# A change to a kernel

A Trainium2 kernel in Tile. Each change is traced through the code before it is run; then its result is given, and at the end why.

## The inputs

From the reference program:

~~~python
D_MODEL = 1024
BATCH = 1
SEQ = 512
DEPTH = 2
DEC_BATCH = 1
DEC_SEQ = 512
PAST_LEN = 128
PLE_DIM = 256
GRID_W = 64
N_BRANCH = 4
BRANCH_W = D_MODEL // 2
RET_HEADS = 4
RET_QK = BRANCH_W // (2 * RET_HEADS)
RET_V = BRANCH_W // RET_HEADS
RET_CHUNK = 128
ROPE_BASE = 10000.0
NAT_HEADS = 8
NAT_HD = BRANCH_W // NAT_HEADS
NAT_WIN_ROWS = 8
NAT_WIN_COLS = 16
LRU_BLOCKS = 8
LRU_BW = BRANCH_W // LRU_BLOCKS
LRU_CONV = 4
LRU_C = 8.0
HGRN_HEADS = 4
HGRN_DK = BRANCH_W // HGRN_HEADS
HGRN_DV = BRANCH_W // HGRN_HEADS
HGRN_CHUNK = 32
EPS = 1e-6
IN_SPLIT_SIZES = (
    RET_HEADS * RET_QK, RET_HEADS * RET_QK, RET_HEADS * RET_V, BRANCH_W,
    BRANCH_W, BRANCH_W, BRANCH_W, BRANCH_W,
    BRANCH_W, BRANCH_W,
    HGRN_HEADS * HGRN_DK, HGRN_HEADS * HGRN_DK, HGRN_HEADS * HGRN_DK,
    HGRN_HEADS * HGRN_DV, BRANCH_W,
)
W_IN = sum(IN_SPLIT_SIZES)
IN_SPLIT_POINTS = tuple(int(c) for c in np.cumsum(IN_SPLIT_SIZES)[:-1])
F32 = jnp.float32
~~~

The reference program's inputs, by name, type and shape:

~~~text
x_prompt: float32 [1, 512, 1024]
x_sample: float32 [1, 512, 1024]
p_prompt: float32 [2, 1, 512, 256]
p_sample: float32 [2, 1, 512, 256]
norm_mix: float32 [2, 1024]
w_in: float32 [2, 1024, 7168]
ret_decay_logit: float32 [2, 2, 4]
nat_rpb: float32 [2, 8, 15, 31]
lru_conv_w: float32 [2, 4, 512]
lru_conv_b: float32 [2, 512]
lru_wa: float32 [2, 2, 8, 64, 64]
lru_ba: float32 [2, 2, 512]
lru_wx: float32 [2, 2, 8, 64, 64]
lru_bx: float32 [2, 2, 512]
lru_lambda: float32 [2, 2, 512]
hgrn_lb_logits: float32 [2, 2, 512]
hgrn_norm: float32 [2, 512]
w_branch: float32 [2, 4, 512, 1024]
w_merge: float32 [2, 4, 1024, 1024]
w_out: float32 [2, 1024, 1024]
ple_norm: float32 [2, 1024]
w_ple_gate: float32 [2, 1024, 1024]
w_ple_proj: float32 [2, 256, 1024]
final_norm: float32 [1024]
~~~

## The kernel

This version passes the check below. Parts that the changes do not touch are left out, as marked.

~~~python
import itertools
from contextlib import ExitStack
import numpy as np
import concourse.bass as bass
import concourse.tile as tile
from concourse import bacc, mybir
from concourse.bass_utils import run_bass_kernel_spmd
F32 = mybir.dt.float32
F32R = mybir.dt.float32r
U8 = mybir.dt.uint8
AF = mybir.ActivationFunctionType
ALU = mybir.AluOpType
# ... lines 13 to 15 left out
P = 128
T = 512
DM = 1024
KD = 8
DEPTH = 2
EPS = 1e-6
END = object()
SPLIT = np.cumsum([0, 256, 256, 512, 512, 512, 512, 512, 512, 512, 512, 512, 512, 512, 512, 512])
(C_RQ, C_RK, C_RV, C_RG, C_NQ, C_NK, C_NV, C_NG, C_LX, C_LG, C_HQ, C_HFF, C_HFB, C_HI, C_HG) = [
    int(c) for c in SPLIT[:-1]]
# ... lines 26 to 30 left out
        for base in (C_HQ, C_HFF, C_HFB, C_HG):
# ... lines 32 to 34 left out
    for base, n in ((C_RQ, 2), (C_RK, 2), (C_RG, 4)):
# ... lines 36 to 62 left out
VOFF = {}
# ... lines 64 to 75 left out
class Trunk:
    def __init__(self, ctx, tc, io, order, dbg=None):
        self.tc = tc
        self.nc = tc.nc
        self.io = io
        self.order = order
        self.dbg = dbg or {}
        self.sb = ctx.enter_context(tc.tile_pool(name="sb", bufs=1))
# ... lines 84 to 92 stand in the diff
        return self.sb.tile([P, 4, T], dt, tag="b8", name=name, bufs=5)
    def m2(self, name):
        return self.sb.tile([P, T], F32, tag="m2", name=name, bufs=8)
    def tiny(self, name, w=4):
        return self.sb.tile([P, w], F32, tag=f"tiny{w}", name=name, bufs=6)
    def mm(self, name):
        return self.ps.tile([P, T], F32, tag="mm", name=name, bufs=4)
    def co(self, name):
        return self.ps.tile([P, T], F32, tag="co", name=name, bufs=4)
    @staticmethod
    def view(t, off, dims):
        ap = t[:] if not isinstance(t, bass.AP) else t
        return bass.AP(ap.tensor, ap.offset + off, [list(ap.ap[0])] + [list(d) for d in dims])
    def setup(self):
        nc, sb, io = self.nc, self.sb, self.io
# ... lines 108 to 112 left out
        self.ident = const("ident", [P, P], io["ident"])
# ... lines 114 to 116 left out
        self.lvl = sb.tile([P, 5, P], U8, tag="lvl", name="lvl")
# ... lines 118 to 122 left out
        V = nc.vector
        vec = self.vec
        def keep(name, w):
            return sb.tile([P, w], F32, tag=name, name=name)
# ... lines 127 to 129 left out
        V.tensor_scalar(out=ax, in0=x, scalar1=-1.0, scalar2=None, op0=ALU.mult)
        V.tensor_tensor(out=ax, in0=ax, in1=x, op=ALU.max)
# ... lines 132 to 136 left out
        V.tensor_scalar(out=q, in0=u, scalar1=2.0 / 17.0, scalar2=None, op0=ALU.mult)
        for n in range(7, 0, -1):
            V.scalar_tensor_tensor(out=q, in0=q, scalar=2.0 / (2 * n + 1), in1=u, op0=ALU.add, op1=ALU.mult)
        V.scalar_tensor_tensor(out=q, in0=q, scalar=2.0, in1=s, op0=ALU.add, op1=ALU.mult)
        V.tensor_scalar(out=sp, in0=x, scalar1=-1.0, scalar2=0.0, op0=ALU.mult, op1=ALU.max)
        V.tensor_add(sp, sp, q)
        self.cA = keep("cA", 16)
        V.tensor_scalar(out=self.cA, in0=sp[:, 0:16], scalar1=-4.0, scalar2=None, op0=ALU.mult)
        self.lgam = keep("lgam", 16)
        V.tensor_scalar(out=self.lgam, in0=sp[:, 16:32], scalar1=-1.0, scalar2=None, op0=ALU.mult)
        lo = VOFF["lb"]
        a0, a1 = vec[:, lo:lo + 8], vec[:, lo + 8:lo + 16]
        mx, e0, e1, rs, lb = keep("lb_m", 8), keep("lb_e0", 8), keep("lb_e1", 8), keep("lb_r", 8), keep("lb_v", 16)
        V.tensor_tensor(out=mx, in0=a0, in1=a1, op=ALU.max)
# ... lines 151 to 162 left out
        V.tensor_scalar(out=self.fa, in0=lb, scalar1=-0.5, scalar2=0.5, op0=ALU.mult, op1=ALU.add)
        V.tensor_scalar(out=self.fb, in0=lb, scalar1=0.5, scalar2=0.5, op0=ALU.mult, op1=ALU.add)
        V.tensor_scalar(out=self.ka, in0=self.fa, scalar1=0.5, scalar2=None, op0=ALU.mult)
        V.tensor_scalar(out=self.nka, in0=self.fa, scalar1=-0.5, scalar2=None, op0=ALU.mult)
# ... lines 167 to 173 left out
        self.R = [sb.tile([P, 4], F32, tag=f"R{g}", name=f"R{g}") for g in range(2)]
        self.bd = sb.tile([P, 16, 64], F32, tag="bd", name="bd")
    def vcol(self, name, l, i):
        o = (VOFF[name] if l is None else VOFF[(name, l)]) + i
        return self.vec[:, o:o + 1]
    def split(self, src, hi, lo, scale=1.0):
        nc = self.nc
        nc.scalar.activation(hi, src, AF.Copy, scale=scale)
# ... lines 182 to 186 left out
    def weights(self, l, unit):
        nc, sb = self.nc, self.sb
        i = UIDX[unit]
        raw = sb.tile([P, DM], F32, tag="wr", name=f"wr{i}", bufs=3)
        nc.sync.dma_start(out=raw, in_=self.io["wu"][l, i])
        hi = sb.tile([P, DM], F32R, tag="wh", name=f"wh{i}", bufs=2)
        lo = sb.tile([P, DM], F32R, tag="wl", name=f"wl{i}", bufs=2)
        self.split(raw, hi[:], lo[:])
        return hi, lo
    def mm3(self, out, wh, wl, xh, xl, start, stop):
        t = self.nc.tensor
        t.matmul(out, lhsT=wh, rhs=xh, start=start, stop=False)
        t.matmul(out, lhsT=wh, rhs=xl, start=False, stop=False)
        t.matmul(out, lhsT=wl, rhs=xh, start=False, stop=stop)
    def ztile(self, l, unit, xh=None, xl=None):
        wh, wl = self.weights(l, unit)
        ps = self.mm("z")
        for k in range(KD):
# ... lines 205 to 210 stand in the diff
        for q in range(4):
            wh, wl = self.weights(l, ("v", base, q))
            for kk in range(2):
                k = 2 * q + kk
                w = slice(512 * kk, 512 * kk + 512)
# ... lines 216 to 223 stand in the diff
        out["V"] = V
        yield
    def rcol(self, sq, n, r):
        nc = self.nc
        c1 = self.co("ss")
        for c in range(4):
            nc.tensor.matmul(c1[:, c:c + 1], lhsT=sq[:, 128 * c:128 * c + 128], rhs=self.ones, start=True, stop=True)
        ms = self.tiny("ms")
        nc.vector.tensor_scalar(out=ms, in0=c1[:, 0:4], scalar1=1.0 / n, scalar2=EPS, op0=ALU.mult, op1=ALU.add)
        nc.gpsimd.tensor_tensor(out=r, in0=ms, in1=self.mhalf, op=ALU.pow)
    def rrow(self, r):
        c2 = self.co("rr")
        for c in range(4):
            self.nc.tensor.matmul(c2[:, 128 * c:128 * c + 128], lhsT=r[:, c:c + 1].to_broadcast([P, P]),
                                  rhs=self.ident, start=True, stop=True)
        return c2
    def rinv(self, sq, n):
        r = self.tiny("rt")
        self.rcol(sq, n, r)
        return self.rrow(r)
    def sumsq(self, acc, x, first, eng=None):
        nc = self.nc
        if first:
            nc.scalar.activation(acc, x, AF.Square)
        else:
# ... lines 249 to 262 stand in the diff
        t = self.s2("ot")
        if gain is None:
# ... lines 265 to 273 stand in the diff
        return b
    def x_src(self, g, l, m):
        return self.io["xT"][g, m] if l == 0 else self.x1[g][m]
    def norm_input(self, g, eng=None):
        acc = self.s2("acc")
        for m in range(8):
            x = self.s2("xin")
            self.nc.sync.dma_start(out=x, in_=self.io["xT"][g, m])
            self.sumsq(acc, x, m == 0, eng)
            yield
        self.rcol(acc, DM, self.R[g])
        yield
    def make_h(self, g, l):
        nc = self.nc
        r = self.rrow(self.R[g])
        for k in range(KD):
            x = self.s2("xh")
            nc.sync.dma_start(out=x, in_=self.x_src(g, l, k))
            nc.vector.scalar_tensor_tensor(out=x, in0=x, scalar=self.vcol("mix", l, k), in1=r, op0=ALU.mult,
                                           op1=ALU.mult)
            self.split(x, self.hh[:, k], self.hl[:, k])
# ... lines 295 to 306 stand in the diff
            nc.vector.tensor_scalar(out=f[:, i], in0=th, scalar1=self.fa[:, c:c + 1], scalar2=self.fb[:, c:c + 1],
                                    op0=ALU.mult, op1=ALU.add)
            nc.vector.tensor_scalar(out=K[:, 1 - i], in0=th, scalar1=self.nka[:, c:c + 1],
                                    scalar2=self.ka[:, c:c + 1], op0=ALU.mult, op1=ALU.add)
            if i == 0:
                Q = self.k4("Q")
# ... lines 313 to 370 stand in the diff
                    d = c % 2
# ... lines 372 to 397 stand in the diff
                                            in1=view(tprev, 1, [[nblk, 2], [2, np_]]), op=ALU.mult)
# ... lines 399 to 413 stand in the diff
        cs = self.k4("cs")
        nc.sync.dma_start(out=cs[:, 0], in_=self.io["cos"])
        nc.sync.dma_start(out=cs[:, 1], in_=self.io["sin"])
# ... lines 417 to 423 stand in the diff
            sw = self.k4("sw")
            for b in range(4):
                nc.sync.dma_start(out=sw[32 * b:32 * b + 32], in_=raw[32 * (b ^ 1):32 * (b ^ 1) + 32])
            for i in range(2):
                nc.vector.tensor_mul(raw[:, i], raw[:, i], cs[:, 0])
                nc.gpsimd.tensor_mul(sw[:, i], sw[:, i], cs[:, 1])
                nc.vector.tensor_add(raw[:, i], raw[:, i], sw[:, i])
            out[nm] = raw
            yield
    def a_core(self, l, st, out):
        V, q, k = st["V"], st["q"], st["k"]
        dist = self.flat("dist", 896)
        self.nc.sync.dma_start(out=dist, in_=self.io["dist"])
        for n in range(4):
            yield from self.a_head(l, n, V, q, k, dist, out)
    def a_head(self, l, n, V, q, k, dist, out):
        nc = self.nc
        band = self.flat("band", 896)
        c0, c1 = 8 * l + n, 8 * l + 4 + n
        nc.vector.tensor_scalar(out=band, in0=dist, scalar1=self.lgam[:, c0:c0 + 1], scalar2=None, op0=ALU.mult)
        nc.vector.scalar_tensor_tensor(out=band, in0=dist, scalar=self.sp[:, 16 + c1:17 + c1], in1=band,
                                       op0=ALU.mult, op1=ALU.min)
        nc.scalar.activation(band, band, AF.Exp)
        nc.gpsimd.tensor_add(band[:, 384:512], band[:, 384:512], self.ident)
        yield
        S = self.b8("S")
        p0 = 64 * (n % 2)
        kt, qt = k[p0:p0 + 64, n // 2], q[p0:p0 + 64, n // 2]
        for c in range(4):
# ... lines 453 to 467 stand in the diff
        V = out["V"]
        vs = self.dr.tile([8, 64, T], F32, tag="vs", name="vs", bufs=2)
        nc.sync.dma_start(out=vs[:].rearrange("(c a) b f -> (a b) c f", a=2), in_=V)
        vsrc = []
        for b, ks in enumerate((0, 8, 24, 32)):
            if b % 2 == 0:
                t = self.b8("vb")
            for hf in range(2):
                nc.sync.dma_start(out=t[:, 2 * (b % 2) + hf], in_=vs[4 * hf:4 * hf + 4, ks:ks + 32, :])
            vsrc.append([t[:, 2 * (b % 2)], t[:, 2 * (b % 2) + 1]])
        out["v"] = vsrc
        for nm, base, scale in (("q", C_NQ, 0.125), ("k", C_NK, 1.0)):
            out[nm] = []
# ... lines 481 to 487 stand in the diff
                                         z[:].rearrange("p (r b i) -> p r b i", b=4, i=16), AF.Copy, scale=scale)
                else:
                    nc.scalar.activation(d, z, AF.Copy, scale=scale)
                yield
    def b_soft(self, l, h, q, k):
        nc = self.nc
        run = self.s2("run")
        nc.sync.dma_start(out=run[:, 0:489], in_=bass.AP(self.io["rpb"].tensor, (8 * l + h) * 945,
                                                         [[63, 8], [1, 16], [1, 489]]))
        bm = self.k4("bm")[:].rearrange("p a (b t) -> p (a b) t", t=256)
# ... lines 498 to 501 left out
        p0 = 64 * (h % 2)
        qh = q[h // 4][p0:p0 + 64, (h // 2) % 2]
        kh = k[h // 4][p0:p0 + 64, (h // 2) % 2].rearrange("p (r c) -> p r c", c=64)
        S = self.k4("S")
        Sv = S[:].rearrange("p a (b t) -> p (a b) t", t=256)
        for pr in range(2):
            ps = self.co("bs")
            for i in range(2):
                b = 2 * pr + i
                ks = (0, 8, 24, 32)[b]
                nc.tensor.matmul(ps[:, 256 * i:256 * i + 256], lhsT=qh[:, 128 * b:128 * b + 128],
                                 rhs=kh[:, :, ks:ks + 32], start=True, stop=True)
            nc.vector.tensor_tensor(out=S[:, pr], in0=ps, in1=bm[:, pr:pr + 2].rearrange("p a t -> p (a t)"),
                                    op=ALU.add)
        nm, sm = self.tiny("nm"), self.tiny("sm")
        nc.vector.tensor_reduce(out=nm, in_=Sv, axis=AX.X, op=ALU.max, negate=True)
        for b in range(4):
            nc.scalar.activation(Sv[:, b], Sv[:, b], AF.Exp, bias=nm[:, b:b + 1], accum_out=sm[:, b:b + 1])
        nc.vector.reciprocal(sm, sm)
# ... lines 521 to 550 stand in the diff
                                in1=gate[:].rearrange("p (r b i) -> p r b i", b=4, i=16), op=ALU.mult)
        out.append(self.out_pair(t, f"b{pair}"))
# ... lines 553 to 575 stand in the diff
                                    op1=ALU.add)
            for w, a, b in ((0, 2, 512), (1, 1, 512), (3, 0, 511)):
                nc.vector.scalar_tensor_tensor(out=x[:, a:b], in0=z[:, a + w - 2:b + w - 2], scalar=cw(w),
                                               in1=x[:, a:b], op0=ALU.mult, op1=ALU.add)
            yield
        out["X"] = X
    def c_tile(self, l, t, X, out):
        nc = self.nc
        xc = X[:, t]
        u, a, ix = self.k4("cu"), self.k4("ca"), self.k4("ci")
        for d in range(2):
            c = 4 * d + t
            pq = []
            for gt in range(2):
                ps = self.co("cg")
                for b in range(2):
                    r = slice(64 * b, 64 * b + 64)
                    nc.tensor.matmul(ps[r], lhsT=self.bd[r, 8 * d + 4 * gt + t], rhs=xc[r], start=True, stop=True,
                                     tile_position=(64 * b, 64 * b))
                pq.append(ps)
            tr, ti = self.s2("tr"), self.s2("ti")
# ... lines 597 to 601 left out
            nc.scalar.activation(u[:, d], a[:, d], AF.Square)
            nc.vector.scalar_tensor_tensor(out=u[:, d], in0=u[:, d], scalar=1.0, in1=tr, op0=ALU.add, op1=ALU.mult)
            nc.vector.scalar_tensor_tensor(out=ix[:, d], in0=ti, scalar=1.0, in1=xc, op0=ALU.add, op1=ALU.mult)
# ... lines 605 to 611 stand in the diff
        nc.vector.tensor_tensor_scan(out=hb[:, ::-1], data0=a[:, 1, ::-1], data1=ix[:, 1, ::-1], initial=0.0,
                                     op0=ALU.mult, op1=ALU.add)
        nc.gpsimd.tensor_add(hf, hf, hb)
        nc.vector.tensor_mul(hf, hf, gate)
        out.append(self.out_pair(hf, f"c{t}"))
        yield
    def merge(self, l, j, bo, first, last):
        nc = self.nc
        for mp in range(4):
            wh, wl = self.weights(l, ("br", j, mp))
            pj = []
            for i in range(2):
                ps = self.mm("bp")
                for k in range(4):
# ... lines 626 to 635 stand in the diff
                    self.mg[m] = self.m2("mg")
                    dst = self.mg[m]
                else:
                    dst = self.s2("mt")
                nc.vector.scalar_tensor_tensor(out=dst, in0=th, scalar=1.0, in1=pj[i], op0=ALU.add, op1=ALU.mult)
                if not first:
                    nc.gpsimd.tensor_add(self.mg[m], self.mg[m], dst)
                if last:
                    t = self.k4("mhl", F32R)
                    self.split(self.mg[m], t[:, 0], t[:, 1], 0.5)
                    self.mhl[m] = t
                yield
    def w_out(self, g, l, out):
        nc = self.nc
        xh, xl = [t[:, 0] for t in self.mhl], [t[:, 1] for t in self.mhl]
# ... lines 651 to 657 stand in the diff
            nc.vector.tensor_add(x, z, xo)
            out["x"].append(x)
            if m % 4 == 0:
                hi, lo = self.b8("h2h", F32R), self.b8("h2l", F32R)
            hi_, lo_ = hi[:, m % 4], lo[:, m % 4]
            gain = self.vcol("ple", l, m)
            nc.scalar.activation(hi_, x, AF.Copy, scale=gain)
            nc.vector.scalar_tensor_tensor(out=lo_, in0=x, scalar=gain, in1=hi_.bitcast(F32), op0=ALU.mult,
                                           op1=ALU.subtract)
            out["h"].append((hi_, lo_))
            self.sumsq(acc, x, m == 0)
            yield
    def ple(self, g, l, st):
        nc = self.nc
        xs = st["x"]
        pl = []
        for k in range(2):
            pt = self.s2("pin")
# ... lines 676 to 680 left out
        for i in range(2):
            wh, wl = self.weights(l, ("pp", i))
            for m in range(4):
                ps = self.mm("pp")
                for k in range(2):
                    c = slice(256 * m + 128 * k, 256 * m + 128 * k + 128)
                    self.mm3(ps, wh[:, c], wl[:, c], pl[k][:, 0], pl[k][:, 1], k == 0, k == 1)
                if m % 2 == 0:
                    t = self.k4("ppo")
# ... lines 690 to 700 stand in the diff
            nc.vector.scalar_tensor_tensor(out=th, in0=th, scalar=1.0, in1=pp[m], op0=ALU.add, op1=ALU.mult)
            nc.vector.scalar_tensor_tensor(out=xs[m], in0=th, scalar=0.5, in1=xs[m], op0=ALU.mult, op1=ALU.add)
            self.sumsq(acc, xs[m], m == 0)
            if l < DEPTH - 1:
# ... lines 705 to 717 stand in the diff
    def show(self, name, bo):
        if name in self.dbg:
            for n in range(4):
# ... lines 721 to 788 stand in the diff
    if u[0] == "v":
        return w["w_in"][l][256 * u[2]:256 * u[2] + 256, u[1]:u[1] + 512].reshape(2, 128, 512).transpose(1, 0, 2)
    if u[0] == "br":
# ... lines 792 to 794 left out
    src = {"mg": lambda: w["w_merge"][l, u[1]], "wo": lambda: w["w_out"][l], "pg": lambda: w["w_ple_gate"][l]}[u[0]]()
    return src[:, 128 * u[-1]:128 * u[-1] + 128].reshape(8, 128, 128).transpose(1, 0, 2)
def _arrays(w):
# ... lines 798 to 838 left out
    for b, ks in ((0, 0), (1, 8), (3, 32)):
        ws = np.clip(16 * b + i - 8, 0, 48)
        cm.append(np.where((ks + j >= ws) & (ks + j < ws + 16), 0.0, -1e30))
    a["cmask"] = np.stack(cm, axis=1).astype(f)
    return {k: np.ascontiguousarray(v) for k, v in a.items()}
def build(nc, arrays, order=((0, 0), (1, 0), (0, 1), (1, 1)), dbg=()):
    io = {k: nc.dram_tensor(k, v.shape, mybir.dt.from_np(v.dtype), kind="ExternalInput").ap()
          for k, v in arrays.items()}
    io["yT"] = nc.dram_tensor("yT", (2, 8, P, T), F32, kind="ExternalOutput").ap()
# ... lines 848 to 854 stand in the diff
    nc = bacc.Bacc("TRN2", target_bir_lowering=False, num_devices=1)
    build(nc, arrays)
    r = run_bass_kernel_spmd(nc, [arrays], core_ids=[0])
    y = r.results[0]["yT"].reshape(2, DM, T)
    return (np.ascontiguousarray(y[0].T)[None], np.ascontiguousarray(y[1].T)[None])
~~~

## The check

Each version is built for the chip and then run in the instruction-level simulator with its race detector on. The run must end, and the outputs must be finite and agree with the reference within bounds. A version can fail by a data race, a semaphore race, a deadlock, NaN or inf, wrong values, a read of memory that it has not written, or a refusal by the build. The simulator fills memory that was never written with NaN and refuses most reads of bytes that still belong to an earlier tile. Tile gives a tile its slot at its first write; tiles of one tag take their slots in the order in which the code first writes them, while other ready work may be reordered; a deadlock over slots is found when the kernel is built.

## Change 1, to the kernel above

~~~diff
--- before.py
+++ after.py
@@ -84,9 +84,9 @@
         self.ps = ctx.enter_context(tc.tile_pool(name="ps", bufs=1, space=PSUM))
         self.dr = ctx.enter_context(tc.tile_pool(name="dr", bufs=1, space=DRAM))
     def s2(self, name):
-        return self.sb.tile([P, T], F32, tag="s2", name=name, bufs=9)
+        return self.sb.tile([P, T], F32, tag="s2", name=name, bufs=11)
     def k4(self, name, dt=F32):
-        return self.sb.tile([P, 2, T], dt, tag="k4", name=name, bufs=16)
+        return self.sb.tile([P, 2, T], dt, tag="k4", name=name, bufs=15)
     def flat(self, name, w):
         return self.k4(name)[:].rearrange("p a t -> p (a t)")[:, 0:w]
     def b8(self, name, dt=F32):
@@ -205,6 +205,8 @@
             h, lo = (self.hh[:, k], self.hl[:, k]) if xh is None else (xh[k], xl[k])
             c = slice(128 * k, 128 * k + 128)
             self.mm3(ps, wh[:, c], wl[:, c], h, lo, k == 0, k == KD - 1)
+            if k == KD // 2 - 1:
+                yield
         return ps
     def vproj(self, l, base, out):
         ps = [self.mm(f"v{c}") for c in range(4)]
@@ -216,8 +218,8 @@
                 for c in range(4):
                     t = slice(128 * c, 128 * c + 128)
                     self.mm3(ps[c], self.hh[:, k, t], self.hl[:, k, t], wh[:, w], wl[:, w], k == 0, k == KD - 1)
-            if q < 3:
-                yield
+                if k < KD - 1:
+                    yield
         V = self.b8("V")
         for c in range(4):
             self.nc.scalar.activation(V[:, c], ps[c], AF.Copy)
@@ -249,14 +251,21 @@
             s = self.s2("sq")
             nc.scalar.activation(s, x, AF.Square)
             (eng or nc.gpsimd).tensor_tensor(out=acc, in0=acc, in1=s, op=ALU.add)
-    def silu2(self, ps, name):
-        nc = self.nc
+    def whole(self, gen):
+        try:
+            while True:
+                next(gen)
+        except StopIteration as e:
+            return e.value
+    def silu2(self, l, unit, name):
+        nc = self.nc
+        ps = self.whole(self.ztile(l, unit))
         th = self.s2("th")
         nc.scalar.activation(th, ps, AF.Tanh, scale=0.5)
         g = self.s2(name)
         nc.vector.scalar_tensor_tensor(out=g, in0=th, scalar=1.0, in1=ps, op0=ALU.add, op1=ALU.mult)
         return g
-    def finish_head(self, o, gate, gain, name):
+    def finish_head(self, o, gate, gain, name, out):
         nc = self.nc
         sq = self.s2("osq")
         nc.scalar.activation(sq, o, AF.Square)
@@ -265,9 +274,13 @@
             nc.vector.tensor_mul(t, o, gate)
         else:
             nc.vector.scalar_tensor_tensor(out=t, in0=o, scalar=gain, in1=gate, op0=ALU.mult, op1=ALU.mult)
-        r = self.rinv(sq, 128)
-        nc.vector.tensor_mul(t, t, r)
-        return self.out_pair(t, name)
+        yield
+        r = self.tiny("rt")
+        self.rcol(sq, 128, r)
+        yield
+        nc.vector.tensor_mul(t, t, self.rrow(r))
+        out.append(self.out_pair(t, name))
+        yield
     def out_pair(self, t, name):
         b = self.k4("bo" + name, F32R)
         self.split(t, b[:, 0], b[:, 1], 0.5)
@@ -295,12 +308,12 @@
             yield
     def d_proj(self, l, n, out):
         nc = self.nc
-        q = self.silu2(self.ztile(l, ("z", C_HQ + 128 * n)), "q2")
+        q = self.silu2(l, ("z", C_HQ + 128 * n), "q2")
         yield
         f = self.k4("f")
         K = self.k4("K")
         for i, base in ((1, C_HFF), (0, C_HFB)):
-            z = self.ztile(l, ("z", base + 128 * n))
+            z = yield from self.ztile(l, ("z", base + 128 * n))
             th = self.s2("th")
             nc.scalar.activation(th, z, AF.Tanh, scale=0.5)
             c = 8 * l + 4 * (1 - i) + n
@@ -313,58 +326,49 @@
                 nc.vector.tensor_tensor(out=Q, in0=f, in1=q[:].unsqueeze(1).to_broadcast([P, 2, T]), op=ALU.mult)
                 ks = self.s2("ks")
                 nc.gpsimd.tensor_add(ks, K[:, 0], K[:, 1])
-                by = self.co("by")
-                self.d_low(by, 0, lambda o: ks[:, o:o + 32], lambda o: q[:, o:o + 32])
-            yield
-        out.append((Q, f, K, by))
+                kc = self.d_hat(K, 1)
+            yield
+        out.append((Q, f, K, q, ks, kc))
+    def hat(self, t, m, b0, size):
+        return self.view(t, b0, [[2 * m, size // (2 * m)], [T + m, 2], [1, m]])
+    def d_hat(self, K, m):
+        kc = self.s2("kc")
+        self.nc.scalar.activation(self.view(kc, 0, [[2 * m, T // (2 * m)], [m, 2], [1, m]]), self.hat(K, m, 0, T),
+                                  AF.Copy)
+        return kc
     def d_low(self, bank, col, kf, qf):
         for b in range(16):
             r0 = 32 * (b % 4)
             self.nc.tensor.matmul(bank[r0:r0 + 32, col + 32 * (b // 4):col + 32 * (b // 4) + 32], lhsT=kf(32 * b),
                                   rhs=qf(32 * b), start=True, stop=True, tile_position=(0, r0))
     def d_core(self, l, n, st, V, out):
-        Q, f, K, by = st
+        Q, f, K, q, ks, kc = st[n]
         nc = self.nc
         view = self.view
         tp = self.k4("tp")
         AT = self.b8("AT")
-        bx = self.co("bx")
+        ac = self.sb.tile([P, P], F32, tag="ac", name="ac", bufs=2)
         tprev, nblk, toff = view(f, 0, [[1, 2 * T]]), T, 0
-        def hat(t, m, b0, size):
-            return view(t, b0, [[2 * m, size // (2 * m)], [T + m, 2], [1, m]])
+        bank = self.co("by")
+        self.d_low(bank, 0, lambda o: ks[:, o:o + 32], lambda o: q[:, o:o + 32])
         m = 1
         while m <= 256:
-            if m <= 64:
-                kc = self.s2("kc")
-                nc.scalar.activation(view(kc, 0, [[2 * m, T // (2 * m)], [m, 2], [1, m]]), hat(K, m, 0, T), AF.Copy)
-            kh = lambda size: (lambda o: kc[:, o:o + size])
-            qh = lambda size: (lambda o: hat(Q, m, o, size))
+            if m == 8:
+                bank = self.co("bx")
             if m <= 16:
-                bank, col = {1: (by, 128), 2: (by, 256), 4: (by, 384), 8: (bx, 0), 16: (bx, 128)}[m]
-                self.d_low(bank, col, kh(32), qh(32))
+                self.d_low(bank, {1: 128, 2: 256, 4: 384, 8: 0, 16: 128}[m], lambda o: kc[:, o:o + 32],
+                           lambda o: self.hat(Q, m, o, 32))
             elif m == 32:
                 for b in range(8):
                     r0 = 64 * (b % 2)
                     c0 = 256 + 64 * (b // 2)
-                    nc.tensor.matmul(bx[r0:r0 + 64, c0:c0 + 64], lhsT=kh(64)(64 * b), rhs=qh(64)(64 * b), start=True,
-                                     stop=True, tile_position=(0, r0))
+                    nc.tensor.matmul(bank[r0:r0 + 64, c0:c0 + 64], lhsT=kc[:, 64 * b:64 * b + 64],
+                                     rhs=self.hat(Q, m, 64 * b, 64), start=True, stop=True, tile_position=(0, r0))
             elif m == 64:
                 c64 = self.co("c64")
                 for c in range(4):
-                    nc.tensor.matmul(c64[:, 128 * c:128 * c + 128], lhsT=kh(128)(128 * c), rhs=qh(128)(128 * c),
-                                     start=True, stop=True)
-                nc.scalar.activation(view(AT, 0, [[T + 128, 4], [1, 128]]), c64, AF.Copy)
-                nc.scalar.activation(view(AT[0:64], 0, [[T + 128, 4], [1, 64]]),
-                                     bx[0:64, 256:512].rearrange("p (c t) -> p c t", t=64), AF.Copy)
-                nc.scalar.activation(view(AT[64:128], 64, [[T + 128, 4], [1, 64]]),
-                                     bx[64:128, 256:512].rearrange("p (c t) -> p c t", t=64), AF.Copy)
-                ac = self.s2("ac")[:, 0:P]
-                nc.scalar.activation(ac, by[:, 0:128], AF.Copy)
-                for i, (bank, col) in enumerate(((by, 128), (by, 256), (by, 384), (bx, 0), (bx, 128))):
-                    nc.vector.copy_predicated(ac, self.lvl[:, i], bank[:, col:col + 128])
-                for r in range(4):
-                    nc.scalar.activation(view(AT[32 * r:32 * r + 32], 32 * r, [[T + 128, 4], [1, 32]]),
-                                         ac[32 * r:32 * r + 32].rearrange("p (c t) -> p c t", t=32), AF.Copy)
+                    nc.tensor.matmul(c64[:, 128 * c:128 * c + 128], lhsT=kc[:, 128 * c:128 * c + 128],
+                                     rhs=self.hat(Q, m, 128 * c, 128), start=True, stop=True)
             elif m == 128:
                 c128 = self.co("c128")
                 for c in range(4):
@@ -372,26 +376,25 @@
                     o = c ^ 1
                     nc.tensor.matmul(c128[:, 128 * c:128 * c + 128], lhsT=K[:, d, 128 * c:128 * c + 128],
                                      rhs=Q[:, 1 - d, 128 * o:128 * o + 128], start=True, stop=True)
-                nc.scalar.activation(view(AT, 128, [[2 * T + 256, 2], [T - 128, 2], [1, 128]]),
-                                     c128[:].rearrange("p (a b t) -> p a b t", b=2, t=128), AF.Copy)
             else:
+                c256 = [self.co("c256") for _ in range(2)]
                 for half in range(2):
-                    cb = self.co("c256")
                     for i in range(2):
                         c = 2 * half + i
-                        nc.tensor.matmul(cb[:, 256 * i:256 * i + 256], lhsT=K[:, half, 128 * c:128 * c + 128],
+                        nc.tensor.matmul(c256[half][:, 256 * i:256 * i + 256],
+                                         lhsT=K[:, half, 128 * c:128 * c + 128],
                                          rhs=Q[:, 1 - half, 256 * (1 - half):256 * (1 - half) + 256], start=True,
                                          stop=True)
-                    nc.scalar.activation(AT[:, 2 * half:2 * half + 2, 256 * (1 - half):256 * (1 - half) + 256],
-                                         cb[:].rearrange("p (a t) -> p a t", t=256), AF.Copy)
             if m < 256:
                 np_ = nblk // 2
                 full = [[T + m, 2], [2 * m, np_], [1, m]]
                 qv, kv = view(Q, 0, full), view(K, 0, full)
                 tq = view(tprev, 1, [[nblk - 1, 2], [2, np_], [0, m]])
                 tk = view(tprev, nblk + 1, [[-(nblk + 1), 2], [2, np_], [0, m]])
+                nc.gpsimd.tensor_tensor(out=kv, in0=kv, in1=tk, op=ALU.mult)
                 nc.vector.tensor_tensor(out=qv, in0=qv, in1=tq, op=ALU.mult)
-                nc.gpsimd.tensor_tensor(out=kv, in0=kv, in1=tk, op=ALU.mult)
+                if m < 64:
+                    kc = self.d_hat(K, 2 * m)
                 if m < 128:
                     tn = view(tp, toff, [[np_, 2], [1, np_]])
                     nc.vector.tensor_tensor(out=tn, in0=view(tprev, 0, [[nblk, 2], [2, np_]]),
@@ -399,15 +402,41 @@
                     tprev = view(tp, toff, [[1, 2 * np_]])
                     toff += 2 * np_
                     nblk = np_
+            if m == 4:
+                nc.scalar.activation(ac, bank[:, 0:128], AF.Copy)
+                for i in range(3):
+                    nc.vector.copy_predicated(ac, self.lvl[:, i], bank[:, 128 * i + 128:128 * i + 256])
+            elif m == 32:
+                for i in range(2):
+                    nc.vector.copy_predicated(ac, self.lvl[:, 3 + i], bank[:, 128 * i:128 * i + 128])
+                for r in range(2):
+                    p = slice(64 * r, 64 * r + 64)
+                    nc.scalar.activation(view(AT[p], 64 * r, [[T + 128, 4], [1, 64]]),
+                                         bank[p, 256:512].rearrange("p (c t) -> p c t", t=64), AF.Copy)
+                for r in range(4):
+                    p = slice(32 * r, 32 * r + 32)
+                    nc.scalar.activation(view(AT[p], 32 * r, [[T + 128, 4], [1, 32]]),
+                                         ac[p].rearrange("p (c t) -> p c t", t=32), AF.Copy)
+            elif m == 64:
+                for r in range(2):
+                    p = slice(64 * r, 64 * r + 64)
+                    nc.scalar.activation(view(AT[p], 64 - 64 * r, [[T + 128, 4], [1, 64]]),
+                                         view(c64[p], 64 - 64 * r, [[128, 4], [1, 64]]), AF.Copy)
+            elif m == 128:
+                nc.scalar.activation(view(AT, 128, [[2 * T + 256, 2], [T - 128, 2], [1, 128]]),
+                                     c128[:].rearrange("p (a b t) -> p a b t", b=2, t=128), AF.Copy)
+            elif m == 256:
+                for half in range(2):
+                    nc.scalar.activation(AT[:, 2 * half:2 * half + 2, 256 * (1 - half):256 * (1 - half) + 256],
+                                         c256[half][:].rearrange("p (a t) -> p a t", t=256), AF.Copy)
             m *= 2
             yield
-        gate = self.silu2(self.ztile(l, ("z", C_HG + 128 * n)), "G")
+        gate = self.silu2(l, ("z", C_HG + 128 * n), "G")
         yield
         o = self.co("do")
         for c in range(4):
             nc.tensor.matmul(o, lhsT=V[:, c, 128 * n:128 * n + 128], rhs=AT[:, c], start=c == 0, stop=c == 3)
-        out.append(self.finish_head(o, gate, self.vcol("gain", l, n), f"d{n}"))
-        yield
+        yield from self.finish_head(o, gate, self.vcol("gain", l, n), f"d{n}", out)
     def a_proj(self, l, out):
         nc = self.nc
         yield from self.vproj(l, C_RV, out)
@@ -417,7 +446,7 @@
         for nm, base, scale in (("q", C_RQ, 1.0), ("k", C_RK, 0.125)):
             raw = self.k4("raw")
             for i in range(2):
-                z = self.ztile(l, ("z", base + 128 * i))
+                z = yield from self.ztile(l, ("z", base + 128 * i))
                 nc.scalar.activation(raw[:, i], z, AF.Copy, scale=scale)
                 if i == 0:
                     yield
@@ -453,15 +482,12 @@
             ps = self.co("as")
             nc.tensor.matmul(ps, lhsT=kt[:, 128 * c:128 * c + 128], rhs=qt, start=True, stop=True)
             nc.vector.tensor_mul(S[:, c], ps, band[:, 384 - 128 * c:896 - 128 * c])
-            if c % 2:
-                yield
-        gate = self.silu2(self.ztile(l, ("z", C_RG + 128 * n)), "G")
+        gate = self.silu2(l, ("z", C_RG + 128 * n), "G")
         yield
         o = self.co("ao")
         for c in range(4):
             nc.tensor.matmul(o, lhsT=V[:, c, 128 * n:128 * n + 128], rhs=S[:, c], start=c == 0, stop=c == 3)
-        out.append(self.finish_head(o, gate, None, f"a{n}"))
-        yield
+        yield from self.finish_head(o, gate, None, f"a{n}", out)
     def b_proj(self, l, out):
         nc = self.nc
         yield from self.vproj(l, C_NV, out)
@@ -481,7 +507,7 @@
             for i in range(4):
                 if i % 2 == 0:
                     out[nm].append(self.k4("nqk"))
-                z = self.ztile(l, ("z", base + 128 * i))
+                z = yield from self.ztile(l, ("z", base + 128 * i))
                 d = out[nm][i // 2][:, i % 2]
                 if nm == "q":
                     nc.scalar.activation(d.rearrange("p (b r i) -> p r b i", b=4, i=16),
@@ -521,30 +547,34 @@
         for b in range(4):
             nc.vector.tensor_scalar(out=Sv[:, b], in0=Sv[:, b], scalar1=sm[:, b:b + 1], scalar2=None, op0=ALU.mult)
         return Sv
+    def b_turn(self, S, pr):
+        pt = self.co("bt")
+        for i in range(4):
+            self.nc.tensor.transpose(pt[:, 128 * i:128 * i + 128],
+                                     S[:, 2 * pr + i // 2, 128 * (i % 2):128 * (i % 2) + 128], self.ident)
+        t = self.s2("pt")
+        self.nc.scalar.activation(t, pt, AF.Copy)
+        return t
+    def b_val(self, o, pair, pr, pts, vsrc):
+        for i in range(2):
+            b = 2 * pr + i
+            for hf in range(2):
+                for e in range(2):
+                    h = 2 * pair + e
+                    self.nc.tensor.matmul(o[64 * e:64 * e + 64, 128 * b:128 * b + 128],
+                                          lhsT=vsrc[b][hf][:, 64 * h:64 * h + 64],
+                                          rhs=pts[e][:, 256 * i + 128 * hf:256 * i + 128 * hf + 128], start=hf == 0,
+                                          stop=hf == 1, tile_position=(0, 64 * e))
     def b_pair(self, l, pair, Ss, vsrc, out):
         nc = self.nc
+        p0 = [self.b_turn(Ss[e], 0) for e in range(2)]
+        yield
+        p1 = [self.b_turn(Ss[e], 1) for e in range(2)]
         o = self.co("bo")
-        for pr in range(2):
-            pts = []
-            for e in range(2):
-                pt = self.co("bt")
-                for i in range(4):
-                    nc.tensor.transpose(pt[:, 128 * i:128 * i + 128],
-                                        Ss[e][:, 2 * pr + i // 2, 128 * (i % 2):128 * (i % 2) + 128], self.ident)
-                ptS = self.s2("pt")
-                nc.scalar.activation(ptS, pt, AF.Copy)
-                pts.append(ptS)
-            for i in range(2):
-                b = 2 * pr + i
-                for hf in range(2):
-                    for e in range(2):
-                        h = 2 * pair + e
-                        nc.tensor.matmul(o[64 * e:64 * e + 64, 128 * b:128 * b + 128],
-                                         lhsT=vsrc[b][hf][:, 64 * h:64 * h + 64],
-                                         rhs=pts[e][:, 256 * i + 128 * hf:256 * i + 128 * hf + 128], start=hf == 0,
-                                         stop=hf == 1, tile_position=(0, 64 * e))
-            yield
-        gate = self.silu2(self.ztile(l, ("z", C_NG + 128 * pair)), "G")
+        self.b_val(o, pair, 0, p0, vsrc)
+        yield
+        gate = self.silu2(l, ("z", C_NG + 128 * pair), "G")
+        self.b_val(o, pair, 1, p1, vsrc)
         t = self.s2("bt2")
         nc.vector.tensor_tensor(out=t[:].rearrange("p (r b i) -> p r b i", b=4, i=16),
                                 in0=o[:].rearrange("p (b r i) -> p r b i", b=4, i=16),
@@ -553,23 +583,25 @@
         yield
     def b_core(self, l, st, out):
         q, k, v = st["q"], st["k"], st["v"]
-        prev = None
+        done = object()
+        prev = iter(())
         for pair in range(4):
             cur = []
             for e in range(2):
                 cur.append(self.b_soft(l, 2 * pair + e, q, k))
                 yield
-            if prev is not None:
-                yield from self.b_pair(l, pair - 1, prev, v, out)
-            prev = cur
-        yield from self.b_pair(l, 3, prev, v, out)
+                if next(prev, done) is not done:
+                    yield
+            yield from prev
+            prev = self.b_pair(l, pair, cur, v, out)
+        yield from prev
     def c_proj(self, l, out):
         nc = self.nc
         for b in range(2):
             nc.sync.dma_start(out=self.bd[64 * b:64 * b + 64], in_=self.io["lru"][l, b])
         X = self.b8("X")
         for t in range(4):
-            z = self.ztile(l, ("z", C_LX + 128 * t))
+            z = yield from self.ztile(l, ("z", C_LX + 128 * t))
             cw = lambda w: self.vcol("cw", l, 4 * t + w)
             x = X[:, t]
             nc.vector.tensor_scalar(out=x, in0=z, scalar1=cw(2), scalar2=self.vcol("cb", l, t), op0=ALU.mult,
@@ -605,7 +637,7 @@
             yield
         nc.scalar.activation(u, u, AF.Sqrt, scale=-0.25)
         nc.gpsimd.tensor_mul(ix, ix, u)
-        gate = self.silu2(self.ztile(l, ("z", C_LG + 128 * t)), "G")
+        gate = self.silu2(l, ("z", C_LG + 128 * t), "G")
         yield
         hf, hb = self.s2("hfw"), self.s2("hbw")
         nc.vector.tensor_tensor_scan(out=hf, data0=a[:, 0], data1=ix[:, 0], initial=0.0, op0=ALU.mult, op1=ALU.add)
@@ -626,10 +658,10 @@
                     c = slice(512 * i + 128 * k, 512 * i + 128 * k + 128)
                     self.mm3(ps, wh[:, c], wl[:, c], bo[k][:, 0], bo[k][:, 1], k == 0, k == 3)
                 pj.append(ps)
-            yield
+                yield
             for i in range(2):
                 m = 2 * mp + i
-                g = self.ztile(l, ("mg", j, m))
+                g = yield from self.ztile(l, ("mg", j, m))
                 th = self.s2("th")
                 nc.scalar.activation(th, g, AF.Tanh, scale=0.5)
                 if first:
@@ -651,7 +683,7 @@
         acc = out["acc"] = self.s2("acc")
         out["x"], out["h"] = [], []
         for m in range(8):
-            z = self.ztile(l, ("wo", m), xh, xl)
+            z = yield from self.ztile(l, ("wo", m), xh, xl)
             xo = self.s2("xo")
             nc.sync.dma_start(out=xo, in_=self.x_src(g, l, m))
             x = self.m2("x")
@@ -690,11 +722,15 @@
                     pp += [t[:, 0], t[:, 1]]
                 nc.scalar.activation(pp[4 * i + m], ps, AF.Copy)
             yield
-        r = self.s2("R2")
-        nc.scalar.activation(r, self.rinv(st["acc"], DM), AF.Copy)
+        rt = self.tiny("rt")
+        self.rcol(st["acc"], DM, rt)
         acc = self.s2("acc")
+        r = None
         for m in range(8):
-            z = self.ztile(l, ("pg", m), [h for h, _ in st["h"]], [lo for _, lo in st["h"]])
+            z = yield from self.ztile(l, ("pg", m), [h for h, _ in st["h"]], [lo for _, lo in st["h"]])
+            if r is None:
+                r = self.s2("R2")
+                nc.scalar.activation(r, self.rrow(rt), AF.Copy)
             th = self.s2("th")
             nc.vector.tensor_mul(th, z, r)
             nc.scalar.activation(th, th, AF.Tanh, scale=0.5)
@@ -705,13 +741,16 @@
                 self.x1[g][m] = self.dr.tile([P, T], F32, tag=f"x{g}_{m}", name=f"x{g}_{m}")
                 nc.sync.dma_start(out=self.x1[g][m], in_=xs[m])
             yield
+        st["acc2"] = acc
+    def close(self, g, l, st):
+        nc = self.nc
         if l < DEPTH - 1:
-            self.rcol(acc, DM, self.R[g])
+            self.rcol(st["acc2"], DM, self.R[g])
         else:
-            r = self.rinv(acc, DM)
+            r = self.rinv(st["acc2"], DM)
             for m in range(8):
                 y = self.s2("y")
-                nc.vector.scalar_tensor_tensor(out=y, in0=xs[m], scalar=self.vcol("fin", None, m), in1=r,
+                nc.vector.scalar_tensor_tensor(out=y, in0=st["x"][m], scalar=self.vcol("fin", None, m), in1=r,
                                                op0=ALU.mult, op1=ALU.mult)
                 nc.sync.dma_start(out=self.io["yT"][g, m], in_=y)
         yield
@@ -721,68 +760,65 @@
                 for i in range(2):
                     self.nc.sync.dma_start(out=self.dbg[name][n, i], in_=bo[n][:, i].bitcast(F32))
     @staticmethod
-    def mix(dense, side, rate):
-        credit = 0.0
+    def mix(dense, *sides):
+        credit = [0.0] * len(sides)
         for _ in dense:
-            credit += rate
-            while side is not None and credit >= 1.0:
-                credit -= 1.0
-                if next(side, END) is END:
-                    side = None
+            for i, (gen, rate) in enumerate(sides):
+                credit[i] += rate
+                while credit[i] >= 1.0:
+                    credit[i] -= 1.0
+                    next(gen, None)
     @staticmethod
     def drain(*gens):
         for g in gens:
             for _ in g:
                 pass
-    def layer(self, g, l, nxt, first):
+    def layer(self, g, l, nxt, prev):
         chain = itertools.chain
         sa, sb_, sc, sd = {}, {}, {}, {}
         a, b, c, d, dst = [], [], [], [], []
         self.mg, self.mhl = [None] * 8, [None] * 8
-        self.drain(self.b_proj(l, sb_))
+        self.mix(self.b_proj(l, sb_), (prev, 0.5))
+        self.drain(prev)
         bcore = self.b_core(l, sb_, b)
-        self.mix(self.a_proj(l, sa), bcore, 1.0)
-        self.mix(chain(self.c_proj(l, sc), self.vproj(l, C_HI, sd)), bcore, 1.4)
+        self.mix(self.a_proj(l, sa), (bcore, 1.0))
+        self.mix(chain(self.c_proj(l, sc), self.vproj(l, C_HI, sd)), (bcore, 1.4))
         self.drain(bcore)
         self.show("B", b)
         acore = self.a_core(l, sa, a)
-        self.mix(self.d_proj(l, 0, dst), acore, 1.0)
-        core = chain(acore, self.d_core(l, 0, dst[0], sd["V"], d))
-        self.mix(self.merge(l, 1, b, True, False), core, 2.2)
+        self.mix(self.d_proj(l, 0, dst), (acore, 1.0))
+        ccore = chain(*[self.c_tile(l, t, sc["X"], c) for t in range(4)])
+        self.mix(self.merge(l, 1, b, True, False), (acore, 1.0), (ccore, 0.3))
+        dcore = [self.d_core(l, n, dst, sd["V"], d) for n in range(4)]
+        self.mix(self.d_proj(l, 1, dst), (acore, 1.0), (ccore, 0.5), (dcore[0], 0.5))
         self.drain(acore)
         self.show("A", a)
-        ccore = chain(*[self.c_tile(l, t, sc["X"], c) for t in range(4)])
-        self.mix(self.d_proj(l, 1, dst), core, 1.0)
-        core = chain(core, ccore)
-        self.mix(self.merge(l, 0, a, False, False), core, 1.5)
-        core = chain(self.d_core(l, 1, dst[1], sd["V"], d), core)
-        self.mix(self.d_proj(l, 2, dst), core, 3.0)
-        self.drain(core)
+        self.mix(self.merge(l, 0, a, False, False), (dcore[0], 1.0), (dcore[1], 0.7), (ccore, 0.5))
+        self.drain(dcore[0])
+        self.mix(self.d_proj(l, 2, dst), (dcore[1], 1.0), (ccore, 1.0))
+        self.mix(self.d_proj(l, 3, dst), (dcore[1], 1.0), (dcore[2], 1.0), (ccore, 1.0))
+        self.drain(ccore, dcore[1])
         self.show("C", c)
-        core = self.d_core(l, 2, dst[2], sd["V"], d)
-        self.mix(self.d_proj(l, 3, dst), core, 2.0)
-        core = chain(core, self.d_core(l, 3, dst[3], sd["V"], d))
-        self.mix(self.merge(l, 2, c, False, False), core, 2.0)
-        self.drain(core)
+        self.mix(self.merge(l, 2, c, False, False), (dcore[2], 1.0), (dcore[3], 0.8))
+        self.drain(dcore[2], dcore[3])
         self.show("D", d)
         self.drain(self.merge(l, 3, d, False, True))
         st = {}
-        side = iter(())
-        if nxt is not None:
-            side = self.make_h(*nxt)
-        self.mix(self.w_out(g, l, st), side, 1.0)
+        side = iter(()) if nxt is None else self.make_h(*nxt)
+        self.mix(self.w_out(g, l, st), (side, 0.5))
         self.drain(side)
         self.drain(self.ple(g, l, st))
+        return self.close(g, l, st)
     def run(self):
         self.x1 = {0: [None] * 8, 1: [None] * 8}
         self.setup()
         gs = sorted({g for g, l in self.order})
         self.drain(self.norm_input(gs[0], self.nc.vector))
         self.drain(self.make_h(*self.order[0]))
-        for g in gs[1:]:
-            self.drain(self.norm_input(g))
+        prev = itertools.chain(*[self.norm_input(g) for g in gs[1:]])
         for i, (g, l) in enumerate(self.order):
-            self.layer(g, l, self.order[i + 1] if i + 1 < len(self.order) else None, i == 0)
+            prev = self.layer(g, l, self.order[i + 1] if i + 1 < len(self.order) else None, prev)
+        self.drain(prev)
 def _pack_unit(w, l, u):
     if u[0] == "z":
         return w["w_in"][l][:, u[1]:u[1] + 128].reshape(8, 128, 128).transpose(1, 0, 2)
@@ -848,7 +884,8 @@
     d = {k: nc.dram_tensor("dbg" + k, (4, 2, P, T), F32, kind="ExternalOutput").ap() for k in dbg}
     with tile.TileContext(nc) as tc:
         with ExitStack() as ctx:
-            Trunk(ctx, tc, io, list(order), d).run()
+            with tc.manual_schedule(engines={mybir.EngineType.PE}):
+                Trunk(ctx, tc, io, list(order), d).run()
 def kernel(**inputs):
     w = {k: np.asarray(v) for k, v in inputs.items()}
     arrays = _arrays(w)
~~~

### Trace

1. Hunks in order.
- `s2` bufs 9 to 11, `k4` bufs 16 to 15.
- `ztile` becomes a generator that yields after k = 3, holding one `mm` bank.
- `vproj` yields after every k below 7, holding its four `mm` banks.
- `whole` is new; `silu2` runs a whole ztile; `finish_head` becomes a generator.
- `d_proj`, `d_hat`, `d_core`: banks `by`, `bx`, `c64`, `c128`, `c256` on tag `co`, and new tag `ac` (512 bytes, 2 slots).
- `a_proj`, `b_proj`, `c_proj`, `merge`, `w_out`, `ple` use `yield from self.ztile`.
- `b_pair` is split into three segments, `b_core` steps it between softmaxes.
- `close` is split from `ple`; `mix` takes several sides; `layer` and `run` are reordered.
- `build` wraps the run in `tc.manual_schedule(engines={mybir.EngineType.PE})`.

2. Space. `s2` grows by 2 × 2048 = 4096 bytes per partition, `k4` shrinks by 1 × 4096, and `ac` adds 2 × 512 = 1024. Net growth is 1 KiB. The constants in setup (lines 108 to 122 and 167 to 173) are left out, so the total cannot be formed. No finding rests on it.

3. Generators and return values. `z = yield from self.ztile(...)` receives `return ps`. `whole` returns `e.value`, the same tile. The printed callers in the projections, `merge`, `w_out` and `ple` are converted, and `silu2` now takes `(l, unit, name)` at each printed call. `b_soft` stays a plain function, since its result is indexed as `S[:, 2 * pr + i // 2, ...]`. This closes.

4. `d_core` values. `by` receives the diagonal at columns 0 to 127 and levels m = 1, 2, 4 at 128, 256 and 384. At m = 4 `ac` takes columns 0:128 and then i = 0, 1, 2 at 128i + 128. `bx` is taken at m = 8 and holds m = 8, 16 at 0, 128 and m = 32 at 256 to 511. At m = 32 `self.lvl[:, 3 + i]` selects the last two. The 64-wide diagonal blocks of AT are written before the 32-wide ones overwrite their inner diagonal. Does narrowing the c64 copy leave AT unwritten? For r = 0 it writes partitions 0:64 at column 64 of each diagonal block, for r = 1 partitions 64:128 at column 0. The other two quarters come from `bank[p, 256:512]`. The 128 × 128 diagonal blocks are complete, and c128 and c256 fill the rest. This closes.

5. `kc` reads. `kc = self.d_hat(K, 2 * m)` follows `kv` in the code, for m = 1 to 32, so kc exists for levels 2 to 64; level 1 comes from `kc = self.d_hat(K, 1)` in `d_proj`. Each read has its writer, and Tile tracks those dependences. This closes.

6. The first mixes of `layer`. `self.mix(self.b_proj(l, sb_), (prev, 0.5))`: does prev need an `mm` bank while b_proj's vproj holds all four? `norm_input` calls `rcol`, and `close` calls `rcol` or `rinv`; these use `self.co("ss")` and `self.co("rr")`. No `mm` bank is requested. This closes.

7. `self.mix(self.a_proj(l, sa), (bcore, 1.0))`. a_proj begins with `yield from self.vproj(l, C_RV, out)`. The line `ps = [self.mm(f"v{c}") for c in range(4)]` asks for four tiles of tag "mm", `bufs=4`. At k = 0 all four are first written, so all four slots are taken. They are read only by `nc.scalar.activation(V[:, c], ps[c], AF.Copy)` after the loop, so none is released before the k = 7 matmuls. The yields fall after k = 0, 1, ..., 6: seven yields with all banks open. At rate 1.0 each is followed by exactly one `next(bcore)`.

8. What do the seven bcore steps contain?
- Step 1: softmax of head 0.
- Step 2: after `next(prev, done)` on the empty iterator, softmax of head 1.
- Step 3: prev becomes pair 0's `b_pair`; softmax of head 2.
- Step 4: `next(prev, done)` runs segment one of pair 0 (two `bt` banks on `co`), then the extra yield.
- Step 5: softmax of head 3.
- Step 6: segment two, with p1, `o = self.co("bo")` and `b_val(..., 0, ...)`, then the extra yield.
- Step 7: the head loop ends and `yield from prev` runs segment three, beginning `gate = self.silu2(l, ("z", C_NG + 128 * pair), "G")`.

`silu2` runs `self.whole(self.ztile(l, unit))`, which asks for `self.mm("z")` and issues all 24 matmuls. Step 7 falls after the yield at k = 6, before vproj's k = 7 matmuls are emitted.

9. Can that z tile get a slot? The tags for `z` and `v0` to `v3` are the same "mm" with four slots, and every slot belongs to an open v tile. The first z matmul waits for one to be released. That release needs the Scalar copy of the bank, which needs vproj's k = 7, `stop` matmul. In code order on PE that matmul stands after the z matmuls. Without a fixed PE order the scheduler may take the ready k = 7 matmuls first, since they write tiles that already have slots. The diff removes that freedom: `tc.manual_schedule(engines={mybir.EngineType.PE})` leaves PE in the order written, as its name and engine argument say. The Trainium skill's PSUM page likewise states that matmuls start and complete in program order, so no matmul behind the waiting one can pass it in the chip either. The cycle is z matmul, slot release, V copy, k = 7 matmul, z matmul.

10. Could an earlier count shift step 7 past the last yield? `mix` starts with credit 0, and bcore is freshly created as `bcore = self.b_core(l, sb_, b)` just before. vproj has no yield before k = 0, and a_proj does nothing before vproj. The count therefore holds: yield 7 is k = 6. The meeting is in the first layer call, on every schedule that keeps PE order.

11. The remaining places, briefly. bcore has 2 + 3 × 5 + 3 = 20 steps. a_proj yields 8 + 2 × 4 = 16 times, and c_proj's 8 yields at 1.4 give 11 credits, so bcore is finished before the C_HI vproj opens its banks. In `merge`, two `pj` tiles and one half-done ztile hold three `mm` banks, and a side's gate takes the fourth and frees it without needing merge. These do not block. On `mm` banks, only the a_proj meeting does.

12. Weighing. Values, kc reads and AT coverage close. The deciding fault is the gate's fifth `mm` tile, requested between vproj's k = 6 and k = 7 with PE held to code order. It should appear when the kernel is built, where slot deadlocks are found. The residual doubt is how strictly the manual schedule keeps order and the unformed space total. The forecast is a deadlock.

Verdict before the run: it deadlocks (chance of passing: 7 in 100).

### Result

The version deadlocked.

~~~text
DeadlockException: Deadlock detected!
Tile wh24_1034 (needed by I-1036, InstActivation from kernel.py::181) is waiting for a slot of tag 'wh' of pool 'sb' (bufs=2); all of that tag's slots are held by wh23_920, wh56_938.
Tile z_942 (needed by I-943, InstMatmult from kernel.py::198) is waiting for a slot of tag 'mm' of pool 'ps' (bufs=4); all of that tag's slots are held by v0_679, v1_680, v2_681, v3_682.
Tile wr26_1220 (needed by I-1221, InstDMACopy from kernel.py::191) is waiting for a slot of tag 'wr' of pool 'sb' (bufs=3); all of that tag's slots are held by wr24_1032, wr25_1105, wr57_1171.
If the tiles on a line above must be live at the same time, raise bufs= for their tag or give some of them another tag.
  line 893, in kernel: build(nc, arrays)
  line 885, in build: with tile.TileContext(nc) as tc:
~~~

## Trying a fix

Trace steps 7 to 9 found it: z_942 is the gate's fifth "mm" tile; v0_679 to v3_682 fill bufs=4. Rate 0.8 gives five bcore steps inside vproj. The same slip recurs on "k4": merge 1 asks for 16 of 15 slots, so ccore starts later.

~~~diff
--- before.py
+++ after.py
@@ -782,5 +782,5 @@
         self.drain(prev)
         bcore = self.b_core(l, sb_, b)
-        self.mix(self.a_proj(l, sa), (bcore, 1.0))
+        self.mix(self.a_proj(l, sa), (bcore, 0.8))
         self.mix(chain(self.c_proj(l, sc), self.vproj(l, C_HI, sd)), (bcore, 1.4))
         self.drain(bcore)
@@ -789,5 +789,5 @@
         self.mix(self.d_proj(l, 0, dst), (acore, 1.0))
         ccore = chain(*[self.c_tile(l, t, sc["X"], c) for t in range(4)])
-        self.mix(self.merge(l, 1, b, True, False), (acore, 1.0), (ccore, 0.3))
+        self.mix(self.merge(l, 1, b, True, False), (acore, 1.0), (ccore, 0.08))
         dcore = [self.d_core(l, n, dst, sd["V"], d) for n in range(4)]
         self.mix(self.d_proj(l, 1, dst), (acore, 1.0), (ccore, 0.5), (dcore[0], 0.5))
~~~

The gate, step 7, moves to yield 9, after V's copies. Steps 12 + 11 still exceed bcore's 20 before C_HI. At merge yield 6 the k4 count was b 4, Q/f/K 3, raw 2, dist 1, band 1, a 2, c 3 = 16; ccore now starts at yield 13, peak 14. Later k4 counts also reach 14 at most. The space total and left-out lines remain the risk; a pass is likely. Chance of passing: 80 in 100.

The patched version passed the check.

The run confirms that both edits together pass; no chip ran the patched version. The first cures the fault for the check, giving up some overlap of `b_core` with `a_proj`. It is a count, not a guard: the `C_HI` `vproj` likewise relies on `b_core` ending first. No run tested the `k4` count of 16 or the 0.08 edit alone, so "The same slip recurs" is unproven; that edit leaves one `ccore` step in merge 1.

## Why change 1 failed

The deciding rule comes from the code and the message: where an engine is held to code order, a full tag that one of its own instructions requests must be released without work which that engine emits after the request.

Before the change `vproj` yielded only three times with its banks open, so in the mix with `a_proj` no gate fell inside it. That kernel could still emit a gate inside the `C_HI` `vproj`: 8 steps plus 9 from 7 × 1.4 reach step 17, pair 2's gate. PE was not under `manual_schedule` there, so the ready v matmuls could go first.

On a chip. The build stops while the instructions are being ordered, so no program exists and nothing reaches a chip.

The trace in hindsight. The forecast was right. No fault was missed in steps 7 to 9, which decided it, and the recount agrees, as it does with 20 `b_core` steps, 16 `a_proj` yields and 11 credits from `c_proj`. The message bears out that PE order is kept strictly enough; step 9 had read this from the name `manual_schedule` and its argument, a guess then. The space total of step 2 could not be formed; the patched version leaves every `bufs` as it was, and its pass shows that the tiles fit. Step 11's "These do not block" counted only `mm` banks. Whether 15 `k4` slots would have sufficed at the old `ccore` rate of 0.3 is not settled, since the patched version lowered that rate too.

To carry over. When a change fixes one engine's issue order and adds yields inside an accumulation that holds every slot of a tag, step the interleaved generators by hand and check that none requests that tag before the holder's last matmul is emitted.
